# A change to a kernel

A Trainium2 kernel in raw Bass for eight cores. Each change is traced through the code before it is run; then its result is given, and at the end why.

## The inputs

From the reference program:

~~~python
D_MODEL = 1024
BATCH = 8
SEQ = 2048
DEPTH = 1
DEC_BATCH = 128
DEC_SEQ = 8
PAST_LEN = 16384
CONV_W = 4
LRU_WIDTH = D_MODEL
LRU_BLOCKS = 8
LRU_BLOCK = LRU_WIDTH // LRU_BLOCKS
LRU_C = 8.0
GDN_HEADS = 8
GDN_DK = 128
GDN_DV = 128
GDN_KEY_W = GDN_HEADS * GDN_DK
GDN_VAL_W = GDN_HEADS * GDN_DV
GDN_QKV_W = 2 * GDN_KEY_W + GDN_VAL_W
GDN_CHUNK = 64
NORM_EPS = 1e-6
IN_SPLITS = (LRU_WIDTH, LRU_WIDTH, GDN_QKV_W, GDN_VAL_W, GDN_HEADS, GDN_HEADS, D_MODEL, D_MODEL)
IN_WIDTH = sum(IN_SPLITS)
def setup_inputs(seed: int = 0) -> dict:
    key = jax.random.key(seed)
    ks = jax.random.split(key, 24)
    f32 = jnp.float32
    nrm = lambda k, shape, s: jax.random.normal(k, shape, f32) * s
    a_u = jax.random.uniform(ks[14], (DEPTH, LRU_WIDTH), f32, 0.9, 0.999)
    dt = jnp.exp(jax.random.uniform(ks[17], (DEPTH, GDN_HEADS), f32, np.log(0.001), np.log(0.1)))
    return {
        "x_prompt": nrm(ks[0], (BATCH, SEQ, D_MODEL), 1.0),
        "x_sample": nrm(ks[1], (DEC_BATCH, DEC_SEQ, D_MODEL), 1.0),
        "state_lru_conv": nrm(ks[2], (DEPTH, DEC_BATCH, CONV_W - 1, LRU_WIDTH), 1.0),
        "state_lru_h": nrm(ks[3], (DEPTH, DEC_BATCH, LRU_WIDTH), 0.5),
        "state_gdn_conv": nrm(ks[4], (DEPTH, DEC_BATCH, CONV_W - 1, GDN_QKV_W), 1.0),
        "state_gdn_S": nrm(ks[5], (DEPTH, DEC_BATCH, GDN_HEADS, GDN_DK, GDN_DV), 0.1),
        "norm_pre": 1.0 + nrm(ks[6], (DEPTH, D_MODEL), 0.05),
        "norm_post": 1.0 + nrm(ks[7], (DEPTH, D_MODEL), 0.05),
        "w_in": nrm(ks[8], (DEPTH, D_MODEL, IN_WIDTH), D_MODEL ** -0.5),
        "lru_conv_w": nrm(ks[9], (DEPTH, CONV_W, LRU_WIDTH), CONV_W ** -0.5),
        "lru_conv_b": nrm(ks[10], (DEPTH, LRU_WIDTH), 0.02),
        "lru_wa": nrm(ks[11], (DEPTH, LRU_BLOCKS, LRU_BLOCK, LRU_BLOCK), LRU_BLOCK ** -0.5),
        "lru_ba": nrm(ks[12], (DEPTH, LRU_WIDTH), 0.02),
        "lru_wx": nrm(ks[13], (DEPTH, LRU_BLOCKS, LRU_BLOCK, LRU_BLOCK), LRU_BLOCK ** -0.5),
        "lru_bx": nrm(ks[15], (DEPTH, LRU_WIDTH), 0.02),
        "lru_a_logit": jnp.log(a_u) - jnp.log1p(-a_u),
        "gdn_conv_w": nrm(ks[16], (DEPTH, CONV_W, GDN_QKV_W), CONV_W ** -0.5),
        "gdn_A_log": jnp.log(jax.random.uniform(ks[18], (DEPTH, GDN_HEADS), f32, 1.0, 16.0)),
        "gdn_dt_bias": dt + jnp.log(-jnp.expm1(-dt)),
        "gdn_norm_w": 1.0 + nrm(ks[19], (DEPTH, GDN_DV), 0.05),
        "w_br_lru": nrm(ks[20], (DEPTH, LRU_WIDTH, D_MODEL), LRU_WIDTH ** -0.5),
        "w_br_gdn": nrm(ks[21], (DEPTH, GDN_VAL_W, D_MODEL), GDN_VAL_W ** -0.5),
        "w_out": nrm(ks[22], (DEPTH, D_MODEL, D_MODEL), D_MODEL ** -0.5),
    }
~~~

## The kernel

This version passes the check below. Parts that the changes do not touch are left out, as marked.

~~~python
import numpy as np
import concourse.bass as bass
import concourse.mybir as mybir
from concourse.bass_utils import run_bass_kernel_spmd
from contextlib import ExitStack
F32 = mybir.dt.float32
BF16 = mybir.dt.bfloat16
F32R = mybir.dt.float32r
AF = mybir.ActivationFunctionType
ALU = mybir.AluOpType
NCORES = 8
D = 1024
KC = 8
NT = 17
TT = NT * 128
EPS = 1e-6
NV = 169
V_NPRE, V_LCW, V_LCB, V_LBA, V_LBX, V_LAL, V_GCW, V_GNW = 0, 8, 40, 48, 56, 64, 72, 168
SEGS = [(0, 512), (512, 1024), (1024, 1536), (1536, 2048), (2048, 2176)]
class Sig:
    def __init__(self, name, sem, base):
        self.name = name
        self.sem = sem
        self.base = base
        self.n = 0
    def up(self, ins, by=1):
        ins.then_inc(self.sem, by)
        self.n += by
        return self.n
class Eng:
    def __init__(self, e, seen):
        self.e = e
        self.seen = seen
    def wait_ge(self, sig, value):
        if value > self.seen.get(sig, 0):
            self.e.wait_ge(sig.sem, sig.base + value)
            self.seen[sig] = value
def levels(k):
    return 7 if k % 5 < 4 else 3
def gdn_order():
    when = []
    def put(t, *task):
        when.append((t, len(when), task))
    starts, burst = [], []
    tp = tc = th = 0.0
    ends = [(0.0, 0.0)] * 3
    for k in range(20):
# ... lines 48 to 52 left out
        tc = max(tc, tp + 36.0 * f, ends[-2][1] - (8.0 if k % 5 != 1 else 1.0))
        th = max(th, tc + 1.2 * (len(half) - 1) + 2.4 * (2 * levels(k) + 1 if full else 7))
        starts.append((tp, tc, th))
        tp += 36.0 * f
        tc = starts[-1][1] + 1.2 * (len(half) - 1) + 2.4 * (2 * levels(k) + 1 if full else 7)
        th += 36.0
        ends.append((tc, th))
    def next_burst(t):
        return min([b for b in burst if t < b < t + 14.0] + [t + 14.0]) if t < burst[-1] else t
    def post(t, last, k, x):
        put(t, "ors", k, x)
        t = max(t + 2.2, last + 0.6)
        put(t, "on", k, x)
        put(t + 1.8, "ont", k, x)
        put(t + 2.4, "go", k, x)
        return t + 1.8
    last = 0.0
    for k in range(20):
        s = k % 5
        full = s < 4
        f = 1.0 if full else 0.55
        tp, tc, th = starts[k]
        half = (0, 1) if full else (0,)
        gap, late = (4.3, 2.1) if full else (2.4, 1.2)
        for n, (hh, j) in enumerate(((0, 1), (1, 1), (0, 0), (1, 0), (0, 2), (1, 2))):
# ... lines 78 to 89 left out
        for hh in range(2):
# ... lines 91 to 110 left out
        for x in half:
# ... lines 112 to 124 left out
            for lv in range(2, levels(k) + 1):
# ... lines 126 to 128 left out
                    put(t + 0.6, "lb", k, x, lv)
                t += e
                if lv < levels(k) - 1:
                    put(t, "lx", k, x, lv)
                    put(t + 0.5, "lxe", k, x, lv)
                    t += e
            put(t, "uw", k, x)
            put(t + 0.5, "ub", k, x)
            put(t + 0.6, "wc", k, x)
        if full:
            for c in range(4):
                t = th + 9.0 * c
                x, cc = c // 2, c % 2
                if (s, c) == (0, 0):
                    put(t - 0.5, "s00", k)
                put(t, "cs", k, x, cc)
                put(t + 0.5, "cv", k, x, cc)
                put(t + 0.6, "qc", k, x, cc)
                put(t + 1.4, "co", k, x, cc)
                put(t + 1.9, "ce", k, x, cc)
                put(t + 2.7, "s16c", k, x, cc)
                if cc == 1:
                    put(t + 3.4, "os", k, x)
                    put(t + 6.0, "orr", k, x)
                    last = post(next_burst(t + 6.5) + 0.7, last, k, x)
        else:
            for hh in range(2):
                t = th + 20.0 * hh
                put(tc if hh == 0 else t - 7.0, "sq", k, hh)
                put(t, "s1", k, hh)
                put(t + 1.6, "s1c", k, hh)
                put(t + 2.2, "s2", k, hh)
                put(t + 2.8, "sv", k, hh)
                put(t + 3.3, "sc", k, hh)
                put(t + 3.4, "s3", k, hh)
                put(t + 3.9, "so", k, hh)
                for q4 in range(4):
                    put(t + 2.5 + 2.0 * q4, "km", k, hh, q4)
                    put(t + 4.6 + 2.0 * q4, "s4", k, hh, q4)
                    put(t + 5.2 + 2.0 * q4, "s5", k, hh, q4)
            t = th + 20.0 + 4.5
            put(t, "os", k, 0)
            put(t + 2.5, "orr", k, 0)
            last = post(next_burst(t + 3.0) + 0.7, last, k, 0)
    return [task for t, i, task in sorted(when)]
def lru_order():
    when = []
    def put(t, *task):
        when.append((t, len(when), task))
    at = [23.0 * (i // 5) + 5.2 * (i % 5) for i in range(42)]
    for i in range(40):
        g, s = i // 5, i % 5
        t, t1 = at[i], at[i + 1]
        put(t, "x", g, s)
        put(t - 1.0, "zi", g, s)
        put(t + 1.9, "za", g, s)
        put(t1 + 1.8, "cv", g, s)
        put(t + 2.8 if s < 4 else t + 1.0, "gt", g, s)
        put(t + 4.7 if s < 4 else t + 1.9, "sl", g, s)
        put(t + 5.4 if s < 4 else t + 2.5, "gm", g, s)
        put(t1 + 3.0, "xh", g, s)
        put(t1 + 3.7, "xf", g, s)
        put(t1 + 4.9, "ri", g, s)
        put(t1 + 5.5, "th", g, s)
        put(t1 + 6.9, "b1", g, s)
    for g in range(8):
        t = 23.0 * (g + 1)
        put(t - 6.0, "ea", g, 0)
# ... lines 197 to 208 left out
class K:
    def __init__(self):
        self.nc = bass.Bass("TRN2", target_bir_lowering=False)
        self.st = ExitStack()
        self.nsb = 0
        self.live, self.idle = [], []
        self.seen = {e: {} for e in ("pe", "act", "dve", "pool", "sp")}
    def sig(self, name):
        if self.idle:
            s = Sig(name, *self.idle.pop())
        else:
            s = Sig(name, self.st.enter_context(self.nc.semaphore(name)), 0)
        self.live.append(s)
        return s
    def dsig(self, name):
        return Sig(name, self.st.enter_context(self.nc.semaphore(name)), 0)
    def end_phase(self):
        self.idle += [(s.sem, s.base + s.n) for s in self.live]
        self.live = []
    def sb(self, ph, name, shape, dt=F32):
        self.nsb += 1
        return ph.enter_context(self.nc.sbuf_tensor("s%d_%s" % (self.nsb, name), shape, dt))
    def bank(self, i, a=0, b=512):
        return self.pst[i // 2][:, (i % 2) * 512 + a:(i % 2) * 512 + b]
    def bank16(self, i):
        return self.pst[i // 2][:, (i % 2) * 512:(i % 2) * 512 + 512].bitcast(BF16)
    def xsrc(self, i):
        return self.xp[i * 128:(i + 1) * 128, :] if i < 16 else self.xs
    def ydst(self, i):
        return self.yp[i * 128:(i + 1) * 128, :] if i < 16 else self.ys
    def build(self):
        nc, st = self.nc, self.st
        with st:
            self.io()
            self.pst = [st.enter_context(nc.psum_tensor("ps%d" % i, [128, 1024], F32)) for i in range(4)]
# ... lines 244 to 260 left out
    def io(self):
        nc = self.nc
        def i(name, shape):
            return nc.dram_tensor(name, shape, F32, kind="ExternalInput").ap()
        def o(name, shape):
            return nc.dram_tensor(name, shape, F32, kind="ExternalOutput").ap()
        self.xp, self.xs = i("xp", [2048, D]), i("xs", [128, D])
        self.slc, self.slh = i("slc", [48, D]), i("slh", [16, D])
        self.sgc, self.sgS = i("sgc", [48, 3072]), i("sgS", [16, 8, 128, 128])
        self.vecs_d, self.npost_d = i("vecs", [128, NV]), i("npost", [1, D])
        self.alog_d, self.dtb_d = i("alog", [1, 8]), i("dtb", [1, 8])
# ... lines 272 to 275 left out
        self.grow_d = [nc.dram_tensor("grow%d" % a, [48, TT], BF16, kind="Internal").ap() for a in range(2)]
# ... lines 277 to 281 left out
    def persistent(self):
# ... lines 283 to 287 left out
        self.W = [[sb(st, "w%d_%d" % (j, hh), [128, KC, 128], BF16) for j in range(4)] for hh in range(2)]
        self.w_in = [[self.dsig("w_in%d_%d" % (hh, j)) for j in range(4)] for hh in range(2)]
        self.mneg, self.mneg_b = sb(st, "mneg", [128, 128], BF16), sb(st, "mnegb", [128, 128], BF16)
        self.selc = sb(st, "selc", [128, 16])
# ... lines 292 to 295 left out
        self.egc, self.kdc = sb(st, "egc", [128, NT, 8]), sb(st, "kdc", [128, NT, 8])
        self.eglb, self.eglS = sb(st, "eglb", [128, 16, 8]), sb(st, "eglS", [128, 16, 8])
        self.stg_lc, self.stg_lh = sb(st, "stg_lc", [128, 8, 51]), sb(st, "stg_lh", [128, 8, 17])
    def load_w(self, e, hh, j, src):
        self.w_in[hh][j].up(e.dma_start(out=self.W[hh][j][:], in_=src), 16)
    def early(self, ph):
        sb = self.sb
        self.onesf = sb(ph, "onesf", [128, 128])
        self.uincl, self.lstr = sb(ph, "uincl", [128, 128]), sb(ph, "lstr", [128, 128])
        self.uincl_b, self.lstr_b = sb(ph, "uinclb", [128, 128]), sb(ph, "lstrb", [128, 128])
        self.negA, self.dtb = sb(ph, "negA", [128, 8]), sb(ph, "dtbs", [128, 8])
    def phase_a(self, ph):
        nc, sb = self.nc, self.sb
        NB = 4
        alog, clru = sb(ph, "alog", [128, 8]), sb(ph, "clru", [128, 8])
        blk, selT = sb(ph, "blk", [128, 128]), sb(ph, "selT", [16, 128])
        st_c, st_h = sb(ph, "st_c", [48, 3072 + D]), sb(ph, "st_h", [16, D])
        vecs_in, loaded, st_in = self.dsig("vecs_in"), self.dsig("const_in"), self.dsig("state_in")
        made, ident, masks, blkp, blks = self.sig("mask_step"), self.sig("identity"), self.sig("masks"), self.sig("blk_psum"), self.sig("blk_sbuf")
        stp, stc, consts, logA = self.sig("state_psum"), self.sig("state_copied"), self.sig("consts"), self.sig("exp_A")
# ... lines 316 to 353 left out
                def tri(t, sels):
                    made.up(e.memset(t[:], 1.0))
                    for pat, op, base, cm in sels:
                        q.wait_ge(made, made.n)
                        made.up(e.affine_select(out=t[:], in_=t[:], pattern=pat, compare_op=op, fill=0.0, base=base,
                                                channel_multiplier=cm))
# ... lines 360 to 424 left out
                def evac(i):
                    q.wait_ge(xtr, i + 1)
                    q.wait_ge(vecs_in, 16)
                    xns.up(e.tensor_tensor(out=self.xn[:, :, i * 128:(i + 1) * 128],
                                           in0=self.bank16(i % 2).rearrange("p (k t) -> p k t", t=128),
                                           in1=self.vecs[:, V_NPRE:V_NPRE + 8].unsqueeze(2).broadcast_to([128, KC, 128]), op=ALU.mult))
# ... lines 431 to 472 left out
                def zmm(i):
                    q.wait_ge(xns, i + 1)
                    for k in range(KC):
                        ins = e.matmul(self.bank(2, i * 16, i * 16 + 16), lhsT=self.xn[:, k, i * 128:(i + 1) * 128], rhs=wba[:, k, :],
                                       start=(k == 0), stop=(k == KC - 1))
                    zp.up(ins)
# ... lines 479 to 525 left out
    def phase_gdn(self, ph):
        nc, sb, sig = self.nc, self.sb, self.sig
        order = gdn_order()
        V = self.vecs
        num, S, units, wides = {}, {}, [], []
        for task in order:
# ... lines 532 to 552 left out
        halo = sb(ph, "ghalo", [128, 6, 4], F32R)
        sqb = [[sb(ph, "gsq%d_%d" % (hh, j), [128, 512], BF16) for j in range(2)] for hh in range(2)]
        row = [sb(ph, "grow%d" % i, [6, 2, 512], BF16) for i in range(2)]
        sums = sb(ph, "gsum", [128, 16])
        lsum, rr = (sums[:, 8 * a:8 * a + 8].rearrange("p (c h) -> p c h", h=2) for a in range(2))
        ir = [sb(ph, "gir%d" % i, [128, 4, 2]) for i in range(2)]
        qe = [sb(ph, "gqe%d" % i, [128, 4, 2]) for i in range(4)]
        lam = [sb(ph, "glam%d" % i, [128, 4, 2]) for i in range(3)]
        nlam = [sb(ph, "gnl%d" % i, [128, 4, 2]) for i in range(3)]
        kt, vr = ([sb(ph, "g%s%d" % (n, i), [128, 4, 128], BF16) for i in range(2)] for n in ("kt", "vr"))
        gD, gS = ([sb(ph, "g%s%d" % (n, i), [128, 4, 128]) for i in range(2)] for n in ("D", "S"))
        kg = [sb(ph, "gkg%d" % i, [128, 4, 128], BF16) for i in range(2)]
        py = [[sb(ph, "gpy%d_%d" % (j, i), [128, 4, 2, 128], BF16) for j in range(2)] for i in range(2)]
        pt = [[sb(ph, "gpt%d_%d" % (j, i), [128, 4, 128], BF16) for j in range(2)] for i in range(2)]
        kdec = [sb(ph, "gkd%d" % i, [128, 4, 128], BF16) for i in range(4)]
        aqk = [sb(ph, "gaq%d" % i, [128, 4, 128], BF16) for i in range(4)]
        wT = [sb(ph, "gwT%d" % i, [128, 4, 128], BF16) for i in range(3)]
        ub = [sb(ph, "gub%d" % i, [128, 4, 128]) for i in range(3)]
        vn, qs = sb(ph, "gvn", [128, 2, 128], BF16), sb(ph, "gqs", [128, 2, 128])
        ot = [sb(ph, "got%d" % i, [128, 4, 128]) for i in range(3)]
        on, junk = sb(ph, "gon", [128, 4, 128], BF16), sb(ph, "gjk", [128, 2, 128], BF16)
        ss4 = [sb(ph, "gss%d" % i, [128, 4]) for i in range(3)]
        s32, s16 = sb(ph, "s32", [128, 2, 128]), sb(ph, "s16", [128, 2, 128], BF16)
        s0 = sb(ph, "s0", [128, 16, 128])
        kdm = [sb(ph, "kdm%d" % i, [128, 4, 128], BF16) for i in range(2)]
        wq32 = sb(ph, "wq32", [128, 2, 16, 2, 8])
        wsq = sb(ph, "wsq", [128, 2, 128])
        s0_in, s0_out, pgs_out, row_in = self.dsig("s0_in"), self.dsig("s0_out"), self.dsig("pgs_out"), self.dsig("row_in")
        p_b, p_u, p_ws = sig("lv_b"), sig("u_psum"), sig("ws_psum")
        v_q, v_s32, dv, av, lv_ = sig("gram_q"), sig("s32"), sig("gdn_dve"), sig("gdn_act"), sig("gdn_pool")
        def done(*task):
            return S[task[0]], num[task]
        def before(n, *task):
            return S[task[0]], num[task] - n
        def seg(k):
            return k % 5
        def heads(k):
            return 2 * (k // 5)
        def nb(k):
            return 4 if seg(k) < 4 else 2
        def ntok(k):
            return SEGS[seg(k)][1] - SEGS[seg(k)][0]
        def tile0(k, x):
            return (SEGS[seg(k)][0] // 128) + 2 * x
        def bc(t, k, x):
            c, h = nb(k) // 2, heads(k)
            return t[:, tile0(k, x):tile0(k, x) + c, h:h + 2].unsqueeze(3).broadcast_to([128, c, 2, 128])
        def bs(t, k, x):
            c = nb(k) // 2
            return t[:, 2 * x:2 * x + c, :].unsqueeze(3).broadcast_to([128, c, 2, 128])
        def m3(t, k):
            return t[:].unsqueeze(1).broadcast_to([128, nb(k), 128])
        def m4(t, k):
            return t[:].unsqueeze(1).unsqueeze(1).broadcast_to([128, nb(k) // 2, 2, 128])
        def b4(ap):
            return ap.rearrange("p (c h) t -> p c h t", h=2)
        def v3(ap):
            return ap.rearrange("p (b t) -> p b t", t=128)
        def half(x, which):
            return 2 + 2 * x + which
        def kqv(k, x, b, a):
            c = 2 * x + b // 2
            return kq[k % 3][:, c, b % 2, a, :] if a is not None else kq[k % 3][:, c, b % 2, :, :].rearrange("p a t -> p (a t)")
        def freed(u):
            k, x = units[u]
            return done("co", k, x, 1) if seg(k) < 4 else done("s4", k, 1, 3)
        def chain_done(k):
            return freed(uidx[(k, 1 if seg(k) < 4 else 0)])
        def y_in(k, x, lv):
            return done("y0", k, x) if lv == 2 else done("ly", k, x, lv - 1)
        def pt_in(k, x, lv):
            return done("d1e", k, x) if lv == 2 else done("lb", k, x, lv - 1)
        def p_in(k, x, lv):
            return done("d1e", k, x) if lv == 2 else done("lxe", k, x, lv - 1)
        def zdone(k, hh, j):
            return done("zcd" if j == 0 else "zca", k, hh, j)
        def zslot(task):
            return num[("conv",) + task[1:]] - 1
        def wide_read(o):
            if o[0] == "proj":
                return zdone(*o[1:]) if o[3] < 3 else done("silu", *o[1:])
            if o[0] == "conv":
                return done("silu", *o[1:])
            if o[0] == "ssum":
                return done("ssc", *o[1:])
            if o[0] == "dec":
                return done("dexp", *o[1:])
            return done("go", *o[1:])
        def wbank(task):
            return wide[task] % 2
        def prior(nm, k, x):
            kk = k - 1 if x == 0 or seg(k - 1) < 4 else k - 2
            return done(nm, kk, x) if kk >= 0 else (S[nm], 0)
        def qs_read(task):
            i = reads.index(task)
            if i == 0:
                return S["ce"], 0
            o = reads[i - 1]
            return done("ce" if o[0] == "qc" else "so", *o[1:])
        def zcopy(q, task, copy, count):
            k, hh, j = task[1:]
            ci, n, blk = zslot(task), ntok(k), 8 * j + heads(k) + hh
            z, b = zbuf[ci % 3], wbank(("proj", k, hh, j))
            q.wait_ge(*done("proj", k, hh, j))
            q.wait_ge(S["conv"], ci - 2)
            if ci >= 3 and seg(convs[ci - 3][0]) < 3:
                q.wait_ge(*done("hs", *convs[ci - 3]))
            if seg(k) < 4:
                if seg(k) == 3:
                    count.up(copy(self.gcT[:, blk, 0:3], self.bank(b, n - 3, n)))
                S[task[0]].up(copy(z[:, 3:3 + n], self.bank(b, 0, n)))
            else:
                q.wait_ge(*done("zin", k, hh, j))
                p3 = self.bank(b, 0, 128).rearrange("p (s t) -> p s t", t=8)
                count.up(copy(self.gcT[:, blk, 3:51].rearrange("p (s i) -> p s i", i=3), p3[:, :, 5:8]))
                S[task[0]].up(copy(z[:, 0:176].rearrange("p (s t) -> p s t", t=11)[:, :, 3:11], p3))
        with nc.Block() as block:
            @block.sync
            def _(e):
                q = Eng(e, self.seen["sp"])
                for task in order:
                    nm, k = task[0], task[1]
                    if nm == "rows":
                        h, c0, n = heads(k), SEGS[seg(k)][0], ntok(k)
                        if k >= 1:
                            q.wait_ge(*done("dec", k - 1, 1 if seg(k - 1) < 4 else 0))
                        for d, t in ((self.grow_d[0], row[0]), (self.grow_d[1], row[1])):
                            row_in.up(e.dma_start(out=t[:, :, 0:n], in_=d[h * 6:h * 6 + 12, c0:c0 + n].rearrange("(h r) t -> r h t", r=6)), 16)
                    elif nm == "sq":
                        hh = task[2]
                        q.wait_ge(s0_out, 64 * (num[task] - 1))
                        s0_in.up(e.dma_start(out=s0[:], in_=self.sgS[:, heads(k) + hh, :, :].rearrange("s k v -> k s v")), 16)
                    elif nm == "s5":
                        hh, q4 = task[2:]
                        q.wait_ge(*done(*task))
                        s0_out.up(e.dma_start(out=self.o_sgs[q4 * 4:(q4 + 1) * 4, heads(k) + hh, :, :].rearrange("s k v -> k s v"),
                                              in_=s0[:, q4 * 4:(q4 + 1) * 4, :]), 16)
                    elif nm == "s16c" and seg(k) == 3 and task[2:] == (1, 1):
                        q.wait_ge(v_s32, num[("ce",) + task[1:]])
                        pgs_out.up(e.dma_start(out=self.o_pgs[heads(k):heads(k) + 2].rearrange("h k v -> k h v"), in_=s32[:]), 16)
                q.wait_ge(s0_out, 64 * 8)
                q.wait_ge(pgs_out, 16 * 4)
            @block.gpsimd
            def _(e):
                q = Eng(e, self.seen["pool"])
                def diag(pr, hh, j):
                    blk = 8 * j + 2 * pr + hh
                    w4 = V[:, V_GCW:V_GCW + 96].rearrange("p (i b) -> p i b", b=24)[:, :, blk:blk + 1].broadcast_to([128, 4, 128])
                    return e.tensor_tensor(out=dg[hh][j][:], in0=self.idf[:].unsqueeze(1).broadcast_to([128, 4, 128]), in1=w4, op=ALU.mult)
                for hh, j in ((0, 1), (1, 1), (0, 0), (1, 0), (0, 2), (1, 2)):
                    d = lv_.up(diag(0, hh, j))
                for task in order:
                    nm, k = task[0], task[1]
                    if nm == "zin":
                        hh, j = task[2:]
                        ci, blk = zslot(task), 8 * j + heads(k) + hh
                        z = zbuf[ci % 3]
                        q.wait_ge(S["conv"], ci - 2)
                        if seg(k) == 0:
                            i = e.memset(z[:, 0:3].bitcast(F32), 0.0)
                        elif seg(k) < 4:
                            q.wait_ge(*done("hs", k - 1, hh, j))
                            i = e.tensor_copy(out=z[:, 0:3], in_=halo[:, hh * 3 + j, 0:3])
                        else:
# ... lines 717 to 740 left out
                    elif nm == "lam":
                        c, h = ntok(k) // 128, heads(k)
                        q.wait_ge(*done("rs", k))
                        if k >= 3:
# ... lines 745 to 749 left out
                    elif nm == "lms":
# ... lines 751 to 753 left out
                        q.wait_ge(*done("lam", k))
                        d = lv_.up(e.tensor_tensor(out=b4(gS[x][:, 0:n, :]), in0=m4(usm, k), in1=bs(lam[k % 3], k, x), op=ALU.mult))
                        q.wait_ge(lv_, d)
                        q.wait_ge(*done("dexp", k, x))
                        S[nm].up(e.tensor_tensor(out=gS[x][:, 0:n, :], in0=gS[x][:, 0:n, :], in1=gD[x][:, 0:n, :], op=ALU.mult))
                    elif nm == "kgd":
                        x = task[2]
                        u, n = uidx[(k, x)], nb(k)
                        q.wait_ge(*done("ktc", k, x))
                        q.wait_ge(*prior("uw", k, x))
                        if u >= 4:
                            q.wait_ge(*freed(u - 4))
# ... lines 766 to 768 left out
                    elif nm == "y0":
                        x, n = task[2], nb(k)
                        q.wait_ge(v_q, num[("qa", k, x)])
                        S[nm].up(e.tensor_tensor(out=py[x][1][:, 0:n, 1, :], in0=m3(self.idb, k), in1=py[x][0][:, 0:n, 0, :], op=ALU.subtract))
                    elif nm == "s00":
                        if k > 0:
                            q.wait_ge(pgs_out, 16 * (k // 5))
                            q.wait_ge(*done("cs", k - 2, 1, 1))
                        lv_.up(e.memset(s32[:], 0.0))
# ... lines 778 to 781 left out
                    elif nm == "sq":
                        hh = task[2]
                        q.wait_ge(S["s1"], num[task] - 2)
                        S[nm].up(e.tensor_copy(out=wq32[:, hh, :, 1, :], in_=kqv(k, 0, hh, 1).rearrange("p (s t) -> p s t", t=8)))
                    elif nm == "km":
                        hh, q4 = task[2:]
                        g, u = num[task] - 1, uidx[(k, 0)]
                        q.wait_ge(S["s4"], g - 1)
                        q.wait_ge(*done("kgd", k, 0))
                        S[nm].up(e.tensor_tensor(out=kdm[g % 2][:], in0=kdec[u % 4][:, hh, :].unsqueeze(1).broadcast_to([128, 4, 128]),
                                                 in1=self.selc[:, q4 * 4:q4 * 4 + 4].unsqueeze(2).broadcast_to([128, 4, 128]), op=ALU.mult))
            @block.tensor
            def _(e):
                q = Eng(e, self.seen["pe"])
                b6 = b7 = None
                def free_bank(task):
                    i = wide[task]
                    if i >= 2:
                        q.wait_ge(*wide_read(wides[i - 2]))
                    return i % 2
                for task in order:
# ... lines 803 to 811 left out
                    elif nm == "conv":
# ... lines 813 to 818 left out
                        for i4 in range(4):
                            if seg(k) < 4:
                                src, dst = z[:, i4:i4 + n], self.bank(b, 0, n)
                            else:
                                src = z[:, 0:176].rearrange("p (s t) -> p s t", t=11)[:, :, i4:i4 + 8]
                                dst = self.bank(b, 0, 128).rearrange("p (s t) -> p s t", t=8)
                            i = e.matmul(dst, lhsT=dg[hh][j][:, i4, :], rhs=src, start=(i4 == 0), stop=(i4 == 3))
                        S[nm].up(i)
                    elif nm == "ssum":
# ... lines 828 to 835 left out
                    elif nm == "dec":
                        x, n = task[2], nb(k)
                        mk = self.mneg if seg(k) < 4 else self.mneg_b
                        q.wait_ge(row_in, 32 * (k + 1))
                        b = free_bank(task)
                        e.matmul(v3(self.bank(b, 0, n * 128)), lhsT=self.idb[:], rhs=m3(mk, k), start=True, stop=False)
# ... lines 842 to 868 left out
                    elif nm == "pt":
                        x, n = task[2], nb(k)
                        q.wait_ge(*done("qa", k, x))
                        for b in range(n):
                            i = e.transpose(out=self.bank16(half(x, 0))[:, b * 128:(b + 1) * 128], in_=py[x][0][:, b, 0, :], identity=self.idb[:])
                        S[nm].up(i)
                    elif nm == "d1":
                        x, n = task[2], nb(k)
                        q.wait_ge(*done("ptc", k, x))
                        for b in range(n):
                            e.matmul(self.bank(half(x, 0), b * 128, b * 128 + 128), lhsT=pt[x][0][:, b, :], rhs=py[x][0][:, b, 0, :], start=True, stop=True)
                        for b in range(n):
                            i = e.matmul(self.bank(half(x, 1), b * 128, b * 128 + 128), lhsT=py[x][0][:, b, 0, :], rhs=pt[x][0][:, b, :], start=True, stop=True)
                        S[nm].up(i)
                    elif nm == "lz":
# ... lines 884 to 889 left out
                        for b in range(n):
                            i = e.matmul(self.bank(half(x, 0), b * 128, b * 128 + 128), lhsT=pt[x][rd][:, b, :], rhs=py[x][rd][:, b, 1, :], start=True, stop=True)
                        S[nm].up(i)
                        if lv < levels(k):
                            for b in range(n):
                                i = e.matmul(self.bank(half(x, 1), b * 128, b * 128 + 128), lhsT=py[x][rd][:, b, 0, :], rhs=pt[x][rd][:, b, :],
                                             start=True, stop=True)
                            p_b.up(i)
                    elif nm == "lx":
# ... lines 899 to 901 left out
                        for b in range(n):
                            i = e.matmul(self.bank(half(x, 0), b * 128, b * 128 + 128), lhsT=pt[x][rd][:, b, :], rhs=py[x][rd][:, b, 0, :], start=True, stop=True)
                        S[nm].up(i)
                    elif nm == "uw":
                        x = task[2]
                        n, L = nb(k), levels(k)
                        q.wait_ge(*done("ly", k, x, L))
                        for b in range(n):
                            i = e.matmul(self.bank(half(x, 0), b * 128, b * 128 + 128), lhsT=py[x][L % 2][:, b, 1, :], rhs=vr[x][:, b, :], start=True, stop=True)
                        p_u.up(i)
                        q.wait_ge(*done("kgd", k, x))
                        q.wait_ge(*done("lb", k, x, L - 1))
                        for b in range(n):
                            i = e.matmul(self.bank(half(x, 1), b * 128, b * 128 + 128), lhsT=kg[x][:, b, :], rhs=py[x][L % 2][:, b, 1, :], start=True, stop=True)
                        S[nm].up(i)
                    elif nm == "cs":
# ... lines 918 to 923 left out
                            q.wait_ge(*b7)
                        for hh in range(2):
                            i = e.matmul(self.bank(6, hh * 128, hh * 128 + 128), lhsT=wT[u % 3][:, cc * 2 + hh, :], rhs=s16[:, hh, :], start=True, stop=True)
                        p_ws.up(i)
                        for hh in range(2):
                            i = e.matmul(self.bank(7, hh * 128, hh * 128 + 128), lhsT=kqv(k, x, cc * 2 + hh, 1), rhs=s16[:, hh, :], start=True, stop=True)
                        S[nm].up(i)
                    elif nm == "co":
                        x, cc = task[2:]
                        u = uidx[(k, x)]
                        q.wait_ge(*done("cv", k, x, cc))
                        q.wait_ge(*done("kgd", k, x))
                        for hh in range(2):
                            i = e.matmul(self.bank(6, 256 + hh * 128, 384 + hh * 128), lhsT=kdec[u % 4][:, cc * 2 + hh, :], rhs=vn[:, hh, :], start=True, stop=True)
                        for hh in range(2):
                            i = e.matmul(self.bank(6, hh * 128, hh * 128 + 128), lhsT=aqk[u % 4][:, cc * 2 + hh, :], rhs=vn[:, hh, :], start=True, stop=True)
                        S[nm].up(i)
                        b6, b7 = done("ce", k, x, cc), done("qc", k, x, cc)
                    elif nm == "ont":
                        x, n = task[2], nb(k)
                        q.wait_ge(*done("on", k, x))
                        b = free_bank(task)
                        for t in range(n):
                            i = e.transpose(out=self.bank16(b)[:, t * 128:(t + 1) * 128], in_=on[:, t, :], identity=self.idb[:])
                        S[nm].up(i)
                    elif nm == "s1":
                        hh = task[2]
                        q.wait_ge(s0_in, 16 * num[task])
                        q.wait_ge(*done("sq", k, hh))
                        q.wait_ge(*done("wc", k, 0))
                        q.wait_ge(*b6)
                        for t in range(16):
                            i = e.matmul(self.bank(6, t * 16, t * 16 + 16), lhsT=s0[:, t, :], rhs=wq32[:, hh, t, :, :].rearrange("p a t -> p (a t)"),
                                         start=True, stop=True)
                        S[nm].up(i)
                    elif nm == "s2":
                        q.wait_ge(*done("s1c", *task[1:]))
                        q.wait_ge(*b7)
                        e.transpose(out=self.bank(7, 0, 128), in_=wsq[:, 0, :], identity=self.idf[:])
                        S[nm].up(e.transpose(out=self.bank(7, 128, 256), in_=wsq[:, 1, :], identity=self.idf[:]))
                    elif nm == "s3":
                        hh, u = task[2], uidx[(k, 0)]
                        q.wait_ge(*done("sv", k, hh))
                        S[nm].up(e.matmul(self.bank(6, 0, 128), lhsT=aqk[u % 4][:, hh, :], rhs=vn[:, hh, :], start=True, stop=True))
                        b6 = b7 = done("so", k, hh)
                    elif nm == "s4":
                        hh, q4 = task[2:]
                        g = num[task] - 1
                        q.wait_ge(*done("km", k, hh, q4))
                        q.wait_ge(*(b7 if q4 % 2 == 0 else b6))
                        for t in range(4):
                            i = e.matmul(self.bank(7 if q4 % 2 == 0 else 6, t * 128, t * 128 + 128), lhsT=kdm[g % 2][:, t, :], rhs=vn[:, hh, :],
                                         start=True, stop=True)
                        S[nm].up(i)
                        if q4 % 2 == 0:
                            b7 = done("s5", k, hh, q4)
                        else:
                            b6 = done("s5", k, hh, q4)
            @block.vector
            def _(e):
                q = Eng(e, self.seen["dve"])
                for task in order:
# ... lines 986 to 999 left out
                    elif nm == "qa":
# ... lines 1001 to 1004 left out
                        q.wait_ge(*done("lms", k, x))
                        v_q.up(e.tensor_tensor(out=py[x][0][:, 0:n, 0, :], in0=g4[:, :, 0, :], in1=gS[x][:, 0:n, :], op=ALU.mult))
                        if u >= 4:
                            q.wait_ge(*freed(u - 4))
                        S[nm].up(e.tensor_tensor(out=aqk[u % 4][:, 0:n, :], in0=g4[:, :, 1, :], in1=gD[x][:, 0:n, :], op=ALU.mult))
                    elif nm == "d1e":
                        x, n = task[2], nb(k)
                        q.wait_ge(*done("d1", k, x))
                        dv.up(e.tensor_copy(out=py[x][1][:, 0:n, 0, :], in_=v3(self.bank(half(x, 0), 0, n * 128))))
                        S[nm].up(e.tensor_copy(out=pt[x][1][:, 0:n, :], in_=v3(self.bank(half(x, 1), 0, n * 128))))
                    elif nm == "ly":
# ... lines 1016 to 1018 left out
                        q.wait_ge(*y_in(k, x, lv))
                        S[nm].up(e.tensor_tensor(out=py[x][lv % 2][:, 0:n, 1, :], in0=v3(self.bank(half(x, 0), 0, n * 128)),
                                                 in1=py[x][(lv - 1) % 2][:, 0:n, 1, :], op=ALU.add))
                    elif nm == "ub":
                        x = task[2]
# ... lines 1024 to 1037 left out
                    elif nm == "ce":
# ... lines 1039 to 1043 left out
                        for hh in range(2):
                            hd = heads(k) + hh
                            i = e.scalar_tensor_tensor(out=s32[:, hh, :], in0=s32[:, hh, :], scalar=self.eglb[:, t, hd:hd + 1],
                                                       in1=self.bank(6, 256 + hh * 128, 384 + hh * 128), op0=ALU.mult, op1=ALU.add)
                            (dv if hh == 0 else v_s32).up(i)
# ... lines 1049 to 1051 left out
                        for hh in range(2):
                            hd = heads(k) + hh
                            i = e.scalar_tensor_tensor(out=ot[o % 3][:, cc * 2 + hh, :], in0=qs[:, hh, :], scalar=self.egc[:, t, hd:hd + 1],
                                                       in1=self.bank(6, hh * 128, hh * 128 + 128), op0=ALU.mult, op1=ALU.add)
                            (dv if hh == 0 else S[nm]).up(i)
# ... lines 1057 to 1071 left out
                    elif nm == "go":
                        x, n, h = task[2], nb(k), heads(k)
                        c0, c, b = tile0(k, x) * 128, nb(k) // 2, wbank(("ont", k, x))
                        q.wait_ge(*done("ont", k, x))
                        for hh in range(2):
                            q.wait_ge(*done("silu", k, hh, 3))
                            dst = self.gdn_out[:, h + hh, c0:c0 + c * 128].rearrange("p (c t) -> p c t", t=128)
                            i = e.scalar_tensor_tensor(out=dst, in0=self.bank16(b)[:, 0:n * 128].rearrange("p (c h t) -> p c h t", h=2, t=128)[:, :, hh, :],
                                                       scalar=V[:, V_GNW:V_GNW + 1], in1=dst, op0=ALU.mult, op1=ALU.mult)
                            (dv if hh == 0 else S[nm]).up(i)
                    elif nm == "sv":
                        hh, u = task[2], uidx[(k, 0)]
                        q.wait_ge(*done("s2", k, hh))
                        q.wait_ge(*done("ub", k, 0))
                        S[nm].up(e.scalar_tensor_tensor(out=vn[:, hh, :], in0=self.bank(7, 0, 128), scalar=nlam[k % 3][:, 0, hh:hh + 1],
                                                        in1=ub[u % 3][:, hh, :], op0=ALU.mult, op1=ALU.add))
                    elif nm == "so":
                        hh, hd = task[2], heads(k) + task[2]
                        o = num[("os", k, 0)] - 1
                        q.wait_ge(*done("s3", k, hh))
                        q.wait_ge(*done("sc", k, hh))
                        q.wait_ge(S["os"], o - 2)
                        q.wait_ge(S["on"], o - 2)
                        S[nm].up(e.scalar_tensor_tensor(out=ot[o % 3][:, hh, :], in0=qs[:, hh, :], scalar=self.egc[:, 16, hd:hd + 1],
                                                        in1=self.bank(6, 0, 128), op0=ALU.mult, op1=ALU.add))
                    elif nm == "s5":
                        hh, q4 = task[2:]
                        hd = heads(k) + hh
                        q.wait_ge(*done("s4", k, hh, q4))
                        for t in range(4):
                            z = q4 * 4 + t
                            i = e.scalar_tensor_tensor(out=s0[:, z, :], in0=s0[:, z, :], scalar=self.eglS[:, z, hd:hd + 1],
                                                       in1=self.bank(7 if q4 % 2 == 0 else 6, t * 128, t * 128 + 128), op0=ALU.mult, op1=ALU.add)
                            (dv if t < 3 else S[nm]).up(i)
            @block.scalar
            def _(e):
                q = Eng(e, self.seen["act"])
                for task in order:
                    nm, k = task[0], task[1]
                    if nm == "zca":
                        zcopy(q, task, lambda o, i: e.copy(out=o, in_=i), av)
                    elif nm == "silu":
                        hh, j = task[2:]
                        c0, c1 = SEGS[seg(k)]
                        n, c = c1 - c0, (c1 - c0) // 128
                        if j == 3:
                            q.wait_ge(*done("proj", k, hh, j))
                            src, dst = self.bank(wbank(("proj", k, hh, j)), 0, n), self.gdn_out[:, heads(k) + hh, c0:c1]
                        else:
                            q.wait_ge(*done("conv", k, hh, j))
                            src = v3(self.bank(wbank(("conv", k, hh, j)), 0, n))
                            if j == 2:
                                if k >= 2:
                                    q.wait_ge(*done("tr", k - 2, 1 if seg(k - 2) < 4 else 0))
                                dst = vf[k % 2][:, 0:c, hh, :]
                            else:
                                if k >= 3:
                                    q.wait_ge(*chain_done(k - 3))
                                dst = kq[k % 3][:, 0:c, hh, 1 - j, :]
                        S[nm].up(e.activation(out=dst, in_=src, func=AF.Silu))
                    elif nm == "dexp":
                        x, n = task[2], nb(k)
                        q.wait_ge(*done("dec", k, x))
                        q.wait_ge(*prior("qa", k, x))
                        S[nm].up(e.activation(out=gD[x][:, 0:n, :], in_=v3(self.bank(wbank(("dec", k, x)), 0, n * 128)), func=AF.Exp))
                    elif nm == "rs":
                        c = ntok(k) // 128
# ... lines 1139 to 1162 left out
                    elif nm == "lxe":
                        x, lv = task[2:]
                        n = nb(k)
                        q.wait_ge(*done("lx", k, x, lv))
                        S[nm].up(e.copy(out=py[x][lv % 2][:, 0:n, 0, :], in_=v3(self.bank(half(x, 0), 0, n * 128))))
                    elif nm == "wc":
                        x = task[2]
                        u, n = uidx[(k, x)], nb(k)
                        q.wait_ge(*done("uw", k, x))
                        if seg(k) < 4:
                            if u >= 3:
                                q.wait_ge(*freed(u - 3))
                            S[nm].up(e.copy(out=wT[u % 3][:, 0:n, :], in_=v3(self.bank(half(x, 1), 0, n * 128))))
                        else:
                            q.wait_ge(S["s1"], 2 * (k // 5))
                            src = self.bank(half(x, 1), 0, 256).rearrange("p (h s t) -> p h s t", h=2, t=8)
                            av.up(e.copy(out=wq32[:, 0, :, 0, :], in_=src[:, 0, :, :]))
                            S[nm].up(e.copy(out=wq32[:, 1, :, 0, :], in_=src[:, 1, :, :]))
                    elif nm == "os":
                        x, n = task[2], nb(k)
# ... lines 1183 to 1211 left out
    def phase_lru(self, ph):
# ... lines 1213 to 1215 left out
        num, S = {}, {}
        for task in order:
# ... lines 1218 to 1232 left out
        def done(*task):
            return S[task[0]], num[task]
        def before(n, *task):
            return S[task[0]], num[task] - n
        def half(s):
            return 0 if s < 2 else 1
        def cols(s):
            c = SEGS[s][0] - 1024 * half(s)
            return slice(c, c + SEGS[s][1] - SEGS[s][0])
        def ntok(s):
            return SEGS[s][1] - SEGS[s][0]
        def ab(g, h):
            w = 1024 + 128 * h
            return ra[(2 * g + h) % 3][:, 0:w], bb[(2 * g + h) % 3][:, 0:w]
        def ab_free(q, g, h):
            u = 2 * g + h - 3
            if u >= 0:
                q.wait_ge(*done("sc", u // 2, u % 2))
        def slot(g, s):
            return num[("x", g, s)] - 1
        def z3(t):
            return t[:, 0:176].rearrange("p (s t) -> p s t", t=11)
        def s8(ap):
            return ap.rearrange("p (s t) -> p s t", t=8)
        def zcopy(q, g, s, copy, count):
            i, n = slot(g, s), ntok(s)
            z, p = zb[i % 3], self.bank(i % 2, 0, n)
            q.wait_ge(*done("x", g, s))
            q.wait_ge(S["cv"], i - 2)
            q.wait_ge(S["zi"], i - 1)
            if s == 3:
                count.up(copy(self.stg_lc[:, g, 0:3], self.bank(i % 2, 509, 512)))
            if s == 4:
                count.up(copy(self.stg_lc[:, g, 3:51].rearrange("p (s i) -> p s i", i=3), s8(p)[:, :, 5:8]))
                return copy(z3(z)[:, :, 3:11], s8(p))
            return copy(z[:, 3:3 + n], p)
        def zc_done(i):
            _, g, s = xs[i]
            return done("za", g, s)
        xs = [task for task in order if task[0] == "x"]
        with nc.Block() as block:
# ... lines 1274 to 1276 left out
                def diag(g):
                    w4 = V[:, V_LCW:V_LCW + 32].rearrange("p (i b) -> p i b", b=8)[:, :, g:g + 1].broadcast_to([128, 4, 128])
                    l_dg.up(e.tensor_tensor(out=dg[g % 2][:], in0=self.idf[:].unsqueeze(1).broadcast_to([128, 4, 128]), in1=w4, op=ALU.mult))
# ... lines 1280 to 1317 left out
            def _(e):
                q = Eng(e, self.seen["pe"])
                for task in order:
# ... lines 1321 to 1344 left out
                    elif nm == "ri":
# ... lines 1346 to 1348 left out
                        q.wait_ge(*done("xh", g, s))
                        q.wait_ge(S["th"], i)
                        e.matmul(self.bank(6, 0, n), lhsT=W[1][0][:, g, :], rhs=xh[i % 2][:, 0:n], start=True, stop=True)
                        S[nm].up(e.matmul(self.bank(7, 0, n), lhsT=W[1][1][:, g, :], rhs=xh[i % 2][:, 0:n], start=True, stop=True))
            @block.scalar
            def _(e):
                q = Eng(e, self.seen["act"])
                for task in order:
# ... lines 1357 to 1378 left out
                    elif nm == "ea":
                        h = s
                        a = ab(g, h)[0]
                        q.wait_ge(*done("th", g, 1 if h == 0 else 4))
                        S[nm].up(e.activation(out=a, in_=a, func=AF.Exp, scale=self.hc[:, g:g + 1], bias=self.hc[:, g:g + 1]))
                    elif nm == "sq":
# ... lines 1385 to 1388 left out
            def _(e):
                q = Eng(e, self.seen["dve"])
                for task in order:
# ... lines 1392 to 1404 left out
                    elif nm == "b1":
                        i, n, h = slot(g, s), ntok(s), half(s)
                        q.wait_ge(*done("th", g, s))
                        q.wait_ge(*done("xf", g, s))
                        ab_free(q, g, h)
# ... lines 1410 to 1446 left out
    def phase_out(self, ph):
        nc, sb, sig = self.nc, self.sb, self.sig
        NB = 4
# ... lines 1450 to 1466 left out
        NU = len(units)
        src = [self.xn, self.xn, self.lru_out, self.gdn_out]
        def weights(c, j):
            hh, i, n = place[c % 2][j]
            return W[hh][i], w_in[hh][i], 16 * (n + c // 2 + 1)
# ... lines 1472 to 1475 left out
                def load(c, which):
                    for j in which:
                        t, s, n = weights(c, j)
                        s.up(e.dma_start(out=t[:], in_=(self.winr[48 + c], self.winr[56 + c], self.wbl_d[c], self.wbg_d[c])[j]), 16)
# ... lines 1480 to 1496 left out
                def load(i):
                    xr_in[i % NB].up(e.dma_start(out=xr[i % NB], in_=self.xsrc(i)), 16)
# ... lines 1499 to 1615 left out
_NC_CACHE = {}
def _program():
    if "nc" not in _NC_CACHE:
        _NC_CACHE["nc"] = K().build()
    return _NC_CACHE["nc"]
def _f(a):
    return np.ascontiguousarray(a, dtype=np.float32)
def kernel(x_prompt, x_sample, state_lru_conv, state_lru_h, state_gdn_conv, state_gdn_S,
# ... lines 1624 to 1654 left out
    R = res.results
# ... lines 1656 to 1668 left out
~~~

## The check

Each version is built for the chip and then run in the instruction-level simulator with its race detector on. The run must end, and the outputs must be finite and agree with the reference within bounds. A version can fail by a data race, a semaphore race, a deadlock, NaN or inf, wrong values, a read of memory that it has not written, or a refusal by the build. The simulator fills memory that was never written with NaN and refuses most reads of bytes that still belong to an earlier tile. The race detector takes semaphore waits and drains, with what follows from them, as order. Queue order serves between TensorE's matmuls and transposes, except in the row-tile case below; on another engine it does not order a compute instruction's write after an earlier compute instruction's read, whatever the distance. It also counts as data races, when nothing orders them, two engines on one PSUM bank and 32-partition quadrant, reads included; two matmuls from different row tiles of one tiling mode into one bank and quadrant; and two Pool instructions in which different Q7 cores both read or both write the same 16 partitions, the cores being counted from each operand's start partition. A wait on an engine's compute instruction covers its earlier compute instructions. Most reads of SBUF or PSUM bytes last written under another tensor's name are refused, padding included.

## Change 1, to the kernel above

~~~diff
--- before.py
+++ after.py
@@ -153,7 +153,7 @@
                     last = post(next_burst(t + 6.5) + 0.7, last, k, x)
         else:
             for hh in range(2):
-                t = th + 20.0 * hh
+                t = th + (20.0 if k < 19 else 11.0) * hh
                 put(tc if hh == 0 else t - 7.0, "sq", k, hh)
                 put(t, "s1", k, hh)
                 put(t + 1.6, "s1c", k, hh)
@@ -166,7 +166,7 @@
                     put(t + 2.5 + 2.0 * q4, "km", k, hh, q4)
                     put(t + 4.6 + 2.0 * q4, "s4", k, hh, q4)
                     put(t + 5.2 + 2.0 * q4, "s5", k, hh, q4)
-            t = th + 20.0 + 4.5
+            t = th + (20.0 if k < 19 else 11.0) + 4.5
             put(t, "os", k, 0)
             put(t + 2.5, "orr", k, 0)
             last = post(next_burst(t + 3.0) + 0.7, last, k, 0)
@@ -580,6 +580,10 @@
         s0_in, s0_out, pgs_out, row_in = self.dsig("s0_in"), self.dsig("s0_out"), self.dsig("pgs_out"), self.dsig("row_in")
         p_b, p_u, p_ws = sig("lv_b"), sig("u_psum"), sig("ws_psum")
         v_q, v_s32, dv, av, lv_ = sig("gram_q"), sig("s32"), sig("gdn_dve"), sig("gdn_act"), sig("gdn_pool")
+        def s0v(k, hh, q4):
+            if (k, hh) == (19, 1):
+                return (gD[1][:], gS[1][:], *(py[1][a][:].rearrange("p b a t -> p (b a t)").bitcast(F32).rearrange("p (b t) -> p b t", t=128) for a in range(2)))[q4]
+            return s0[:, q4 * 4:q4 * 4 + 4, :]
         def done(*task):
             return S[task[0]], num[task]
         def before(n, *task):
@@ -680,13 +684,19 @@
                             row_in.up(e.dma_start(out=t[:, :, 0:n], in_=d[h * 6:h * 6 + 12, c0:c0 + n].rearrange("(h r) t -> r h t", r=6)), 16)
                     elif nm == "sq":
                         hh = task[2]
-                        q.wait_ge(s0_out, 64 * (num[task] - 1))
-                        s0_in.up(e.dma_start(out=s0[:], in_=self.sgS[:, heads(k) + hh, :, :].rearrange("s k v -> k s v")), 16)
+                        src = self.sgS[:, heads(k) + hh, :, :].rearrange("s k v -> k s v")
+                        if (k, hh) == (19, 1):
+                            q.wait_ge(*done("uw", 18, 1))
+                            for q4 in range(4):
+                                s0_in.up(e.dma_start(out=s0v(k, hh, q4), in_=src[:, q4 * 4:q4 * 4 + 4, :]), 16)
+                        else:
+                            q.wait_ge(s0_out, 64 * (num[task] - 1))
+                            s0_in.up(e.dma_start(out=s0[:], in_=src), 16)
                     elif nm == "s5":
                         hh, q4 = task[2:]
                         q.wait_ge(*done(*task))
                         s0_out.up(e.dma_start(out=self.o_sgs[q4 * 4:(q4 + 1) * 4, heads(k) + hh, :, :].rearrange("s k v -> k s v"),
-                                              in_=s0[:, q4 * 4:(q4 + 1) * 4, :]), 16)
+                                              in_=s0v(k, hh, q4)), 16)
                     elif nm == "s16c" and seg(k) == 3 and task[2:] == (1, 1):
                         q.wait_ge(v_s32, num[("ce",) + task[1:]])
                         pgs_out.up(e.dma_start(out=self.o_pgs[heads(k):heads(k) + 2].rearrange("h k v -> k h v"), in_=s32[:]), 16)
@@ -948,12 +958,12 @@
                         S[nm].up(i)
                     elif nm == "s1":
                         hh = task[2]
-                        q.wait_ge(s0_in, 16 * num[task])
+                        q.wait_ge(s0_in, 16 * num[task] if (k, hh) != (19, 1) else s0_in.n)
                         q.wait_ge(*done("sq", k, hh))
                         q.wait_ge(*done("wc", k, 0))
                         q.wait_ge(*b6)
                         for t in range(16):
-                            i = e.matmul(self.bank(6, t * 16, t * 16 + 16), lhsT=s0[:, t, :], rhs=wq32[:, hh, t, :, :].rearrange("p a t -> p (a t)"),
+                            i = e.matmul(self.bank(6, t * 16, t * 16 + 16), lhsT=s0v(k, hh, t // 4)[:, t % 4, :], rhs=wq32[:, hh, t, :, :].rearrange("p a t -> p (a t)"),
                                          start=True, stop=True)
                         S[nm].up(i)
                     elif nm == "s2":
@@ -1100,7 +1110,7 @@
                         q.wait_ge(*done("s4", k, hh, q4))
                         for t in range(4):
                             z = q4 * 4 + t
-                            i = e.scalar_tensor_tensor(out=s0[:, z, :], in0=s0[:, z, :], scalar=self.eglS[:, z, hd:hd + 1],
+                            i = e.scalar_tensor_tensor(out=s0v(k, hh, q4)[:, z % 4, :], in0=s0v(k, hh, q4)[:, z % 4, :], scalar=self.eglS[:, z, hd:hd + 1],
                                                        in1=self.bank(7 if q4 % 2 == 0 else 6, t * 128, t * 128 + 128), op0=ALU.mult, op1=ALU.add)
                             (dv if t < 3 else S[nm]).up(i)
             @block.scalar
~~~

### Trace

1. The diff, hunk by hunk.
   - `gdn_order`: for k=19 the second head's offset becomes 11.0 instead of 20.0, in the loop and in the tail (`os`, `orr`, `post`).
   - `s0v`: for (19,1) the four quarters of the state live in `gD[1]`, `gS[1]` and `py[1][0]`, `py[1][1]` viewed as F32. Otherwise they live in `s0`.
   - sync `sq`: (19,1) waits for `uw(18,1)` and issues four DMAs on `s0_in`. The `s0_out` wait remains for the other cases.
   - sync `s5`: the store reads from `s0v`.
   - PE `s1`: the wait value for (19,1) becomes `s0_in.n`, and lhsT comes from `s0v`.
   - DVE `s5`: the update is done in `s0v`.

2. Shapes. `gD`, `gS` are [128,4,128] F32, 2048 bytes per partition. `py` is [128,4,2,128] BF16, 1024 elements or 2048 bytes, so flattening and bitcasting gives 512 F32, viewed as [128,4,128]. Index t // 4 selects the quarter and t % 4 the block: t=0 gives quarter 0 block 0, t=7 gives quarter 1 block 3, t=15 gives quarter 3 block 3. In `s5`, z = q4*4+t and z % 4 = t. The DMA source `src[:, q4*4:q4*4+4, :]` covers the same s range. No allocation is added. Each tensor is written under its own name by the DMA before `s1` reads it.

3. Are the borrowed buffers free when the DMAs start? k=19 is segment 4, so `half = (0,)` and no unit x=1 follows (18,1). `gD[1]` and `gS[1]` are last read by `qa(18,1)` on DVE. The later `ly(18,1,7)` is on the same engine, and `uw` has `q.wait_ge(*done("ly", k, x, L))`. A wait on that DVE instruction covers the earlier ones. The PE readers of `py[1]` (`pt`, `d1`, `lz`, `lx`) precede `uw` in PE order. `y0` on Pool is consumed through `y_in`. The last `lxe`, level 5, is needed by the level 6 products through `p_in`, as far as the printed lines show. The wait on `uw(18,1)` therefore covers the reuse of these four tensors.

4. Does the shortened schedule deadlock? With th the start for k=19, s1(19,1) falls at th+11.0, and s4(19,0,3) at th+4.6+6.0 = th+10.6, so the PE has issued it already. At that point `b6 = done("s5", 19, 0, 3)`, a DVE task at th+11.2, which needs only s4(19,0,3). Nothing earlier on DVE needs s1(19,1), whose copy `s1c` is at th+12.6. `so(19,1)` at th+14.9 still precedes `os(19,0)` at th+15.5. The Pool `sq(19,1)` at th+4 waits for `s1` at 8−2 = 6, which is already satisfiable. No cycle shows.

5. Count on `s0_in`. `sq` tasks number 8: heads pairs k=4, 9, 14, 19 with two each. DMAs 1 to 7 bring 16 each, 112 in all. The eighth task now adds 4×16 = 64, so the total is 176. `s0_in.n` is read in the tensor block, which stands after the sync block; if the blocks are traced in textual order the value is 176, which requires every increment. That wait by itself is a full total and cannot pass early.

6. The other wait on the same semaphore is s1(19,0): num is 7, so `q.wait_ge(s0_in, 112)`. Which increments can be present at that point? Formerly the eighth load was preceded by `q.wait_ge(s0_out, 64 * 7)`. Those stores follow s5(19,0,*), which follow s4 and s1(19,0), which had already passed 112. So the seventh load was always finished and observed before the eighth could increment. That wait is skipped for (19,1).

7. Does something else on the sync queue restore that order? sq(19,0) is placed at tc and sq(19,1) at th+11−7 = th+4.0. The first s5(19,0,0) is at th+5.2, after sq(19,1). Before the change sq(19,1) was at th+13, behind s5(19,0,3) at th+11.2. So no `s5` wait of (19,0) stands before the new load. The only other sync task that may lie between is `s16c(18,1,1)`, at th of k=18 plus 29.7, waiting for `v_s32` of ce(18,1,1). That DVE result depends on co(18,1,1), at plus 28.4. Since th of k=19 is at least 36 past that of k=18, s1(19,0) comes later on the PE, and ce(18,1,1) says nothing of it.

8. Does `uw(18,1)` restore it? It is a chain task of k=18, whose completion needs `ly`, `kgd` and `lb` of k=18. None of these reads `s0` or waits on `s0_in`. s1(19,0) is issued at th of k=19 and does not precede it.

9. Following the values: after six loads `s0_in` is 96. Sync issues load 7 (16 increments into `s0`), then, after `uw(18,1)`, the four quarter loads (64 increments). All five may be in flight on the same semaphore. The PE waits for 112. For example, 10 increments of load 7 and 6 of the quarter loads also make 112. The Trainium skill's DMA page warns of exactly this: two DMAs in flight that share a semaphore let the wait pass before the earlier one has landed, and completion on one issuing queue is not FIFO. The queue position of load 7 before the quarter loads is thus no order.

10. Consequence: s1(19,0) can be released with part of `s0` not landed. In simulated time load 7 is probably long done, since tc lies well before th+4, so values would likely be right. For these increments the detector, however, takes only waits and drains as order, and no wait orders load 7's increments ahead of the quarter loads'.

11. `s0_out`: sq(19,0) waits for 384, when exactly 24 stores have been issued, and the last wait is 512 with 32 stores. Stores from (19,0) and (19,1) share the semaphore, but only the full total is awaited afterwards. This one is sound. The `s5` DVE updates start after s4(19,1,q4), behind s1(19,1) on the PE, so the 176 wait covers their operands.

12. Weighing: buffer reuse, shapes, totals and schedule hold. The fault is the wait for 112 on `s0_in` by s1(19,0), which increments of the (19,1) loads can now meet. It holds on every schedule in the sense that no order exists. A data race on `s0` would be its companion, but the direct finding is the semaphore. The forecast is a semaphore race.

Verdict before the run: it fails with a semaphore race (chance of passing: 17 in 100).

### Result

The version failed with a semaphore race.

~~~text
SemaphoreRace: SP (I-928) increments semaphore 178:s0_in from 112 to 128 and is not ordered after PE (I-10377)'s wait for it >= 112, which can be met by SP (I-924) (incremented it to 112) and also by this update: on hardware the wait may pass after either.
~~~

## Trying a fix

Step 9 found it: SP I-924 is load 7, SP I-928 the first quarter load, PE I-10377 the wait of `s1(19,0)` for 112. The repair must order the quarter increments after load 7's; a sync wait does so without another semaphore.

~~~diff
--- before.py
+++ after.py
@@ -687,4 +687,5 @@
                         src = self.sgS[:, heads(k) + hh, :, :].rearrange("s k v -> k s v")
                         if (k, hh) == (19, 1):
+                            q.wait_ge(s0_in, 16 * (num[task] - 1))
                             q.wait_ge(*done("uw", 18, 1))
                             for q4 in range(4):
~~~

`num[task]` is 8, so sync waits for 112, reachable by the seven earlier loads alone; the quarter increments then follow every increment that `s1(19,0)` counts. The total of 176 stays. Load 7 needs nothing from later sync tasks, so no deadlock should arise, and no space is added. The remaining risk is a second race, in the borrowed buffers or in left-out lines that depended on the old spacing; the printed waits make that unlikely. Chance of passing: 87 in 100.

The patched version passed the check.

The pass confirms that the added sync wait for 112 cures the fault, and shows no second one; the patched version was not run on a chip. It gives up overlap between load 7 and the quarter loads and holds sync until load 7 lands. "The repair must order the quarter increments after load 7's" is too strong: ordering them after `s1(19,0)`'s wait, or a separate semaphore for them and `s1(19,1)`, would also do.

## Why change 1 failed

By the detector's rule, an increment that a wait did not count is safe once ordered after the wait or after the increments it counted. The removed `s0_out` wait for 448 gave the first order, through the stores of (19,0).

A chip could be harmed: the Trainium skill's DMA page reports, on trn2, stale reads when two DMAs in flight share a semaphore. Here `s1` could read a part of `s0` that has not landed.

The trace in hindsight. Steps 6 to 9 decided it and hold: the lost wait, the early placement of `sq` (19,1), no link from `uw` (18,1), and a count that mixed increments can reach.

Two steps were conditional. Step 5 assumed textual tracing order for `s0_in.n`; the patched version keeps that expression and passes, which fits 176. Step 3 rested partly on left-out `lz` and `lx` lines; the patched version keeps the same borrowed buffers and the `uw` wait, so that doubt closes for the checker. Step 10's "probably long done" was a guess.

To carry over. When a DMA load is moved ahead of the wait that held it back, check every earlier consumer's wait on its semaphore: if the new load can be in flight before that wait has passed, its increments can meet the count, and it needs its own semaphore, or the consumer's wait must take the full total with the new load in it, or it needs a wait, before it is issued, either for the loads that the consumer counts or for something that follows the consumer's wait.
